# A change to a kernel

A Trainium2 kernel in Tile for eight cores. Each change is traced through the code before it is run; then its result is given, and at the end why.

## The inputs

From the reference program:

~~~python
D_MODEL = 1024
BATCH = 1
SEQ = 256
DEPTH = 2
D_MIX = D_MODEL
N_MIXERS = 4
D_GROUP = D_MIX // N_MIXERS
HEADS_PER_MIXER = 4
HEAD_DIM = D_GROUP // HEADS_PER_MIXER
POOL_WINDOWS = (2, 4, 8, 16)
CONV_WIDTH = 3
CHUNK = 128
D_FF = 2816
D_IN = D_GROUP * 7
SPLITS = tuple(D_GROUP * i for i in (1, 2, 3, 4, 5, 6))
ALPHA = (2 * DEPTH) ** 0.25
BETA = (8 * DEPTH) ** -0.25
LN_EPS = 1e-5
kernel_name = "hybrid_headgroup_fourier_pool_conv_gmlp_encoder"
_drawn_inputs = setup_float32
def setup_float32(seed: int = 0) -> dict:
    key = jax.random.key(0)
    ks = jax.random.split(key, 24)
    L = DEPTH
    def nrm(k, shape, scale):
        return jax.random.normal(k, shape, jnp.float32) * scale
    return {
        "x": nrm(ks[0], (BATCH, SEQ, D_MODEL), 1.0),
        "ffn1_w_gate": nrm(ks[1], (L, D_MODEL, D_FF), D_MODEL ** -0.5),
        "ffn1_w_up": nrm(ks[2], (L, D_MODEL, D_FF), D_MODEL ** -0.5),
        "ffn1_w_down": nrm(ks[3], (L, D_FF, D_MODEL), BETA * D_FF ** -0.5),
        "ln1_g": 1.0 + nrm(ks[4], (L, D_MODEL), 0.05),
        "ln1_b": nrm(ks[5], (L, D_MODEL), 0.02),
        "mix_w_in": nrm(ks[6], (L, D_MODEL, D_IN), D_MODEL ** -0.5),
        "pool_w": nrm(ks[7], (L, HEADS_PER_MIXER, HEAD_DIM, HEAD_DIM), HEAD_DIM ** -0.5),
        "pool_scale": 1.0 + nrm(ks[8], (L, D_GROUP), 0.1),
        "conv_w": nrm(ks[9], (L, CONV_WIDTH, D_GROUP), CONV_WIDTH ** -0.5),
        "gmlp_ln_g": 1.0 + nrm(ks[10], (L, D_GROUP), 0.05),
        "gmlp_ln_b": nrm(ks[11], (L, D_GROUP), 0.02),
        "gmlp_w_s": nrm(ks[12], (L, HEADS_PER_MIXER, CHUNK, CHUNK), CHUNK ** -0.5),
        "gmlp_b_s": 1.0 + nrm(ks[13], (L, HEADS_PER_MIXER, CHUNK), 0.02),
        "mix_w_out": nrm(ks[14], (L, D_MIX, D_MODEL), BETA * D_MIX ** -0.5),
        "ln2_g": 1.0 + nrm(ks[15], (L, D_MODEL), 0.05),
        "ln2_b": nrm(ks[16], (L, D_MODEL), 0.02),
        "ffn2_w_gate": nrm(ks[17], (L, D_MODEL, D_FF), D_MODEL ** -0.5),
        "ffn2_w_up": nrm(ks[18], (L, D_MODEL, D_FF), D_MODEL ** -0.5),
        "ffn2_w_down": nrm(ks[19], (L, D_FF, D_MODEL), BETA * D_FF ** -0.5),
        "ln3_g": 1.0 + nrm(ks[20], (L, D_MODEL), 0.05),
        "ln3_b": nrm(ks[21], (L, D_MODEL), 0.02),
    }
def setup_float32(seed=0):
    import zlib
    import numpy as np
    out = dict(_drawn_inputs(seed))
    spreads = {}
    factors = {'pool_scale': 10.966, 'gmlp_ln_g': 17.499, 'gmlp_ln_b': 43.366, 'gmlp_b_s': 22.001}
    for name, (base, spread) in spreads.items():
        noise = np.random.default_rng([zlib.crc32(name.encode()), seed]).standard_normal(out[name].shape)
        drawn = base * np.exp(spread * noise) if base else spread * noise
        out[name] = __import__('jax').numpy.asarray(drawn.astype(out[name].dtype))
    for name, factor in factors.items():
        out[name] = (out[name] * factor).astype(out[name].dtype)
    return out
def setup_inputs():
    return {k: jnp.asarray(v).astype(jnp.bfloat16) for k, v in setup_float32(0).items()}
~~~

## The kernel

This version passes the check below. Parts that the changes do not touch are left out, as marked.

~~~python
import numpy as np
import ml_dtypes
from concourse import mybir
import concourse.bass as bass
BF = mybir.dt.bfloat16
F32 = mybir.dt.float32
AF = mybir.ActivationFunctionType
ALU = mybir.AluOpType
ENG = mybir.EngineType
DEPTH = 2
D = 1024
FF = 352
FT = ((0, 128), (128, 128), (256, 96))
ALPHA = (2 * DEPTH) ** 0.25
EPS = 1e-5
GROUP = [list(range(8))]
NB = 6
YSPLIT = {(0, 1): 64, (1, 0): 64, (3, 1): 64, (4, 0): 64, (5, 1): 64}
ZSPLIT = {(1, 0): 64, (4, 0): 64}
def input_shard_spec():
    ax = ("core_a", "core_b", "hbm")
    return {
        "ffn1_w_gate": (None, None, ax),
        "ffn1_w_up": (None, None, ax),
        "ffn1_w_down": (None, ax, None),
        "ffn2_w_gate": (None, None, ax),
        "ffn2_w_up": (None, None, ax),
        "ffn2_w_down": (None, ax, None),
    }
# ... lines 30 to 54 left out
def kernel(tc, ins, outs):
    nc = tc.nc
    V, A, G, PE, SP = nc.vector, nc.scalar, nc.gpsimd, nc.tensor, nc.sync
# ... lines 58 to 71 left out
    LNS = ("ln1", "ln2", "ln3")
    with tc.sbuf_pool(name="w", bufs=1) as wp, tc.sbuf_pool(name="xb", bufs=1) as xp, \
            tc.sbuf_pool(name="tmp", bufs=2) as tp, tc.psum_pool(name="ps", bufs=1) as pp:
        def T(shape, dt, name):
            return wp.tile(shape, dt, name=name)
        def psum(shape, dt, tag, bufs, name):
            return pp.tile(shape, dt, tag=tag, bufs=bufs, name=name)
        def gu_bank(shape, name, dt=F32):
            return psum(shape, dt, "gu", 3, name)
        def misc_bank(shape, name, dt=F32):
            return psum(shape, dt, "misc", 3, name)
        state = {"anchor": None}
        def load(dst, src):
            ins_ = SP.dma_start(out=dst, in_=src)
            if state["anchor"] is not None:
                tc.add_manual_dep(
                    ins_.ins, state["anchor"].ins.name,
                    mybir.DependencyInfo(mybir.DependencyClass.Sync, mybir.DependencyReason.DATA), reason="pace")
            return ins_
        identb = T([128, 128], BF, "identb")
# ... lines 92 to 99 left out
        wd = [T([128, 3, D], BF, f"wd{i}") for i in range(4)]
        def ffn_loads(i):
            l, nm = i // 2, ("ffn1", "ffn2")[i % 2]
            g = ins[nm + "_w_gate"][l].rearrange("(k p) f -> p k f", p=128)
            u = ins[nm + "_w_up"][l].rearrange("(k p) f -> p k f", p=128)
            dn = ins[nm + "_w_down"][l]
            r = []
            for k in range(0, 8, 2):
                r.append(lambda k=k: load(wg[i][:, k:k + 2, :], g[:, k:k + 2, :]))
                r.append(lambda k=k: load(wu[i][:, k:k + 2, :], u[:, k:k + 2, :]))
            r.append(lambda: load(wd[i][:, 0, :], dn[0:128, :]))
            r.append(lambda: load(wd[i][:, 1, :], dn[128:256, :]))
            r.append(lambda: load(wd[i][0:96, 2, :], dn[256:352, :]))
            return r
        wap = [T([128, 8, 128], BF, f"wap{l}") for l in range(DEPTH)]
# ... lines 115 to 132 left out
        def mix_loads(l):
            wi = ins["mix_w_in"][l].rearrange("(k p) c -> p k c", p=128)
            wo_d = ins["mix_w_out"][l].rearrange("(m r) d -> m r d", m=4)
            r = []
            r.append(lambda: load(wap[l][:, :, 0:64], wi[:, :, bass.ds(grp * 64, 64)]))
            r.append(lambda: load(wap[l][:, :, 64:128], wi[:, :, bass.ds(grp * 64 + 256, 64)]))
            for q in range(4):
                r.append(lambda q=q: load(wt[l][:, :, 32 * q:32 * q + 32], wi[:, :, bass.ds(pid * 32 + 256 * (q + 2), 32)]))
            for k in range(0, 8, 4):
                r.append(lambda k=k: load(wn[l][:, k:k + 4, 96:352], wi[:, k:k + 4, 1536:1792]))
            for p, m in enumerate((2, 0, 1, 3)):
                r.append(lambda p=p, m=m: load(wo[l][32 * p:32 * p + 32, :],
                                               wo_d[m:m + 1, bass.ds(pid * 32, 32), :].rearrange("o r d -> (o r) d")))
            return r
# ... lines 147 to 178 left out
        small.append((pw[64:128, :, :], ins["pool_w"][:, bass.ds(ggrp, 1), :, bass.ds(gpar * 32, 32)].rearrange("l o c j -> (o c) l j")))
        small.append((psc[64:128, :, :], ins["pool_scale"][None, :, bass.ds(gpid * 32, 32)].to_broadcast([64, DEPTH, 32])))
        for dst, src in small:
            G.dma_start(out=dst, in_=src)
        V.memset(selx[:], 0.0)
        for t in wnf:
            V.memset(t[:, 8 * 352:], 0.0)
        for t in (*wgf, *wuf):
            V.memset(t[:, 8 * FF:8 * FF + 32], 0.0)
        for t in (fold[1], *convd, *qall, *vn, zc, cctm):
            G.memset(t[:], 0.0)
        ml0, ml1 = mix_loads(0), mix_loads(1)
        big = ffn_loads(0) + ml0[:7]
        for i, f in enumerate(big):
            f()
        late = []
        late.append((wsr[:], ins["gmlp_w_s"][:, bass.ds(grp, 1), :, :].rearrange("l o q k -> (o q) l k")))
        late.append((cw[32:64, :, :], ins["conv_w"][:, :, bass.ds(pid * 32, 32)].rearrange("l k c -> c l k")))
        late.append((bse[0:1, :, :], ins["gmlp_b_s"][:, bass.ds(grp, 1), :].rearrange("l o q -> o l q")))
        late.append((gmg[:], ins["gmlp_ln_g"][None, :, bass.ds(pid * 32, 32)].to_broadcast([128, DEPTH, 32])))
        late.append((gmb[:], ins["gmlp_ln_b"][None, :, bass.ds(pid * 32, 32)].to_broadcast([128, DEPTH, 32])))
        queue = [ml0[7]] + [lambda d=d: load(*d) for d in late]
        queue += [lambda: load(dseq[:], dft_seq[:, :].rearrange("(t p) c -> p t c", p=128)),
                 lambda: load(band[:], bands[bass.ds(grp, 1), :, :].rearrange("o (t p) c -> p (o t) c", p=128))]
        queue += ml0[8:] + ffn_loads(1)
        f2 = ffn_loads(2)
        queue += f2 + ml1 + ffn_loads(3)
        def pace(anchor, n):
            state["anchor"] = anchor
            for _ in range(n):
                if queue:
                    queue.pop(0)()
        corrg = [T([128, 2, 384], BF, f"corrg{i}") for i in range(2)]
        corrm = T([128, 512], BF, "corrm")
        lnown = T([128, 12], F32, "lnown")
        def bufs(shape, dt, nm):
            return [[xp.tile(shape, dt, name=f"{nm}{b}{h}") for h in range(2)] for b in range(NB)]
        def two(shape, dt, nm):
            t = [[xp.tile(shape, dt, name=f"{nm}{b}{h}") for h in range(2)] for b in range(2)]
            return [t[b % 2] for b in range(NB)]
        def cut(t, n):
            return [(t[:, 8 * c:8 * c + 8 * n].rearrange("p (r f) -> p r f", r=8), c, n) for c in range(0, 128, n)]
        ysend, yrecv = two([128, 8 * 128], BF, "ys"), bufs([128, 8 * 128], BF, "yr")
        zsend = two([128, 128], BF, "zs")
        zbuf = bufs([128, 8 * 128], BF, "zr")
        ypieces = {(b, h): (cut(ysend[b][h], YSPLIT.get((b, h), 128)), cut(yrecv[b][h], YSPLIT.get((b, h), 128)))
                   for b in range(NB) for h in range(2)}
        zpieces = {(b, h): cut(zbuf[b][h], ZSPLIT.get((b, h), 128)) for b in range(NB) for h in range(2)}
        zrecv = [[zbuf[b][h][:].rearrange("p (r f) -> p r f", r=8) for h in range(2)] for b in range(NB)]
        ssend, srecv = two([128, 2], F32, "ss"), bufs([128, 8, 2], F32, "sr")
        ends = [(0, 0, 128), (1, 0, 64), (1, 64, 64)]
        osend = [xp.tile([n, 128], BF, name=f"os{i}") for i, (h, c, n) in enumerate(ends)]
        orecv = [xp.tile([n, 8, 128], BF, name=f"or{i}") for i, (h, c, n) in enumerate(ends)]
        esend = [xp.tile([n, 2], F32, name=f"es{i}") for i, (h, c, n) in enumerate(ends)]
        erecv = [xp.tile([n, 8, 2], F32, name=f"er{i}") for i, (h, c, n) in enumerate(ends)]
        shared = [t[:] for g_ in (yrecv, zbuf[:NB - 1], srecv[:NB - 1], [orecv, erecv]) for r in g_ for t in r]
        xt0 = xp.tile([128, 8, 256], BF, name="xt0")
        xres = [[xp.tile([128, 128], BF, name=f"xres{p}{h}") for h in range(2)] for p in range(2)]
        rows = [[xp.tile([128, 128], BF, name=f"rows{p}{h}") for h in range(2)] for p in range(2)]
        rbc = [[xp.tile([128, 128], BF, name=f"rbc{p}{h}") for h in range(2)] for p in range(2)]
        rs = [xp.tile([128, 1], F32, name=f"rs{h}") for h in range(2)]
        rsb = [xp.tile([128, 1], BF, name=f"rsb{h}") for h in range(2)]
        epsv = [xp.tile([128, 1], F32, name=f"epsv{h}") for h in range(2)]
        with tc.collective(replica_groups=GROUP, shared_outs=shared, sems=45) as cc, \
                tc.manual_schedule(engines={ENG.PE, ENG.DVE, ENG.Activation, ENG.Pool}):
            sem_i = [0]
            def exchange(dst, src, **kw):
                s = cc.sems[sem_i[0]]
                sem_i[0] += 1
                inc = cc.remote_dma_broadcast_einops(dst, src, remote_sem=s, **kw)
                cc.wait_inc(s, inc, acquire=[dst])
            def all_gather(dst, src):
                exchange(dst, src, repeat="R p f -> S p R f")
            def all_to_all(dst, src):
                exchange(dst, src, rearrange="R p S f -> S p R f")
            def warm_up(n):
                w = misc_bank([128, 512], "wps")
                for i in range(n):
                    PE.matmul(w[:], warm[:, 0:128], warm[:], start=True, stop=True)
            def initial():
                for h in range(2):
                    for kk in range(0, 8, 4):
                        t = misc_bank([128, 4, 128], "tps", BF)
                        for k in range(4):
                            PE.transpose(t[:, k, :], xn[:, h, (kk + k) * 128:(kk + k + 1) * 128], identb[:])
                        if kk:
                            A.activation(xt0[:, kk:kk + 4, 128 * h:128 * h + 128], t[:], AF.Copy)
                        else:
                            V.tensor_copy(xt0[:, kk:kk + 4, 128 * h:128 * h + 128], t[:])
            def prep_own():
                for h in range(2):
                    V.tensor_copy(xres[1][h][:].rearrange("p (o t) -> p o t", o=1), xt0[:, bass.ds(vpid, 1), 128 * h:128 * h + 128])
                o = misc_bank([128, 12], "ops")
                PE.matmul(o[:], lnr[:], ownsel[:], start=True, stop=True)
                V.tensor_copy(lnown[:], o[:])
            def prep_ln():
                t = gu_bank([128, 96], "tps", BF)
                PE.transpose(t[:], lnr[:], identb[0:96, 0:96])
                tv = t[:].rearrange("p (j q l k) -> p j l q k", j=3, q=2, l=DEPTH)
                for l in range(DEPTH):
                    V.tensor_copy(gbx[:, 3 * l:3 * l + 3, :, :], tv[:, :, l])
                V.tensor_copy(selx[:, 0:5, 2:4], ownsel[:, 0:10].rearrange("p (a q) -> p a q", q=2))
                for q in range(2):
                    V.tensor_copy(own_bc[:, q, :], ownsel[:, 10 + q:11 + q].to_broadcast([96, 128]))
            def prep_corrx():
                for a0, n in ((0, 4), (4, 2)):
                    t = psum([128, 4, 128], F32, "y", 2, "cps")
                    for a in range(n):
                        PE.matmul(t[:, a, :], selx[:, a0 + a, :], lnr[:], start=True, stop=True)
                    A.activation(corrx[:, a0:a0 + n, :], t[:, 0:n, :], AF.Copy)
            def prep_mix_small(l):
                if l:
                    G.tensor_copy(fold[l][0:64, 0:64], fold[0][0:64, 0:64])
                G.tensor_tensor(fold[l][64:128, 64:96], pw[64:128, l, :], psc[64:128, l, :], ALU.mult)
            def prep_mix_conv(l):
                cwf = tp.tile([64, 3], F32, name="cwf")
                G.tensor_copy(cwf[32:64, :], cw[32:64, l, :])
                for k in range(3):
                    G.tensor_scalar(convd[l][32:64, k, 0:32], identb[32:64, 32:64], cwf[32:64, k:k + 1], None, ALU.mult)
            class Fold:
                def __init__(self, l, bank):
                    self.l, self.bank = l, bank
                def t(self, kk):
                    t = self.bank([128, 4, 128], "tps", dt=BF)
                    for k in range(4):
                        PE.transpose(t[:, k, :], wap[self.l][:, kk + k, :], identb[:])
                    self.w = tp.tile([128, 4, 128], BF, name="wapt")
                    A.activation(self.w[:], t[:], AF.Copy)
                def m(self, kk):
                    f = self.bank([128, 4, 96], "fps")
                    for k in range(4):
                        PE.matmul(f[:, k, :], self.w[:, k, :], fold[self.l][:], start=True, stop=True)
                    if self.l == 0 and kk:
                        V.tensor_copy(wn[self.l][:, kk:kk + 4, 0:96], f[:])
                    else:
                        A.activation(wn[self.l][:, kk:kk + 4, 0:96], f[:], AF.Copy)
            def prep_mix_ws(l):
                t = psum([128, 128], BF, "y" if l else "misc", 2 if l else 3, "tps")
                PE.transpose(t[:], wsr[:, l, :], identb[:])
                A.activation(wst[l][:], t[:], AF.Copy)
            def y_bank(shape, name):
                return psum(shape, F32, "y", 2, name)
            def down_send(b, h, lhs, rhs, nk, scale, order, banks, mid=None, pre=None):
                src, dst = ypieces[b, h]
                ys = [[banks[2 * i + q]([128, 4, n], "yps") for q in range(2)] for i, (_, c, n) in enumerate(src)]
                first = None
                for k, i in order:
                    if mid is not None and k == nk - 1:
                        mid()
                        mid = None
                    _, c, n = src[i]
                    for q in range(2):
                        for d in range(4):
                            m = PE.matmul(ys[i][q][:, d, :], lhs(k, 4 * q + d), rhs(k)[:, c:c + n], start=(k == 0 and d == 0), stop=(k == nk - 1 and d == 3))
                            first = first or m
                if pre is not None:
                    pre()
                for i, (v, c, n) in enumerate(src):
                    V.tensor_scalar(v[:, 0:4, :], ys[i][0][:], scale, None, ALU.mult)
                    A.activation(v[:, 4:8, :], ys[i][1][:], AF.Copy, scale=scale)
                    all_to_all(dst[i][0], v)
                return first
            class Red:
                def __init__(self, b, h, j, l, corr_prev, end=None):
                    self.b, self.h, self.j, self.l, self.cp, self.end = b, h, j, l, corr_prev, end
                    self.c, self.n = (0, 128) if end is None else ends[end][1:]
                    self.pairs = {}
                def pair(self):
                    for v, c, n in ypieces[self.b, self.h][1]:
                        t = tp.tile([128, 4, n], BF, name=f"pair{n}")
                        V.tensor_tensor(t[:], v[:, 0:4, :], v[:, 4:8, :], ALU.add)
                        self.pairs[c] = t
                def sums(self, send=True, moments=True):
                    b, h, p = self.b, self.h, (self.b + 1) % 2
                    self.z, first = [], None
                    for _, c0, n0 in (zpieces[b, h] if self.end is None else [(None, self.c, self.n)]):
                        z = misc_bank([128, n0], "zps")
                        m = PE.matmul(z[:], identb[:], xres[p][h][:, c0:c0 + n0], start=True, stop=False)
                        first = first or m
                        if self.cp is not None:
                            PE.matmul(z[:], corrx[:, self.cp, :], rows[p][h][:, c0:c0 + n0], start=False, stop=False)
                        ys = [(v, c, n) for v, c, n in ypieces[b, h][1] if c0 <= c < c0 + n0]
                        for v, c, n in ys:
                            v, m = (self.pairs[c], 4) if c in self.pairs else (v, 8)
                            for r in range(m):
                                PE.matmul(z[:, c - c0:c - c0 + n], identb[:], v[:, r, :], start=False, stop=(r == m - 1 and c + n == c0 + n0))
                        self.z.append((z, c0, n0))
                        if self.end is None:
                            A.activation(zsend[b][h][:, c0:c0 + n0], z[:], AF.Copy, scale=lnown[:, self.col():self.col() + 1])
                    self.zb = tp.tile([128, 2, 128], BF, name="zb")
                    if send:
                        self.send()
                    if moments:
                        self.moments()
                    return first
                def col(self):
                    return 4 * self.j + 2 * self.l
                def moments(self):
                    for z, c, n in self.z:
                        A.activation(self.zb[:, 0, c:c + n], z[:], AF.Copy)
                        A.activation(self.zb[:, 1, c:c + n], z[:], AF.Square)
                        if self.end is not None:
                            A.activation(zsend[self.b][self.h][:, c:c + n], z[:], AF.Copy, scale=lnown[:, self.col():self.col() + 1])
                def send(self):
                    b, h = self.b, self.h
                    if self.end is None:
                        for v, c, n in zpieces[b, h]:
                            all_gather(v, zsend[b][h][:, c:c + n])
                def stats(self):
                    b, h, c, n = self.b, self.h, self.c, self.n
                    snd, rcv = (ssend[b][h], srecv[b][h]) if self.end is None else (esend[self.end], erecv[self.end])
                    s = misc_bank([n, 2], "sps")
                    for i in range(2):
                        PE.matmul(s[:, i:i + 1], self.zb[:, i, c:c + n], ones_b[:], start=True, stop=True)
                    V.tensor_copy(snd[:], s[:])
                    all_gather(rcv[:], snd[:])
            def chain_steps(b, h):
                st = tp.tile([128, 2], F32, name="st")
                V.tensor_reduce(st[:], srecv[b][h][:].rearrange("p r s -> p s r"), mybir.AxisListType.X, ALU.add)
                yield
                msq = tp.tile([128, 1], F32, name="msq")
                V.scalar_tensor_tensor(msq[:], st[:, 0:1], st[:, 0:1], epsln[:], ALU.mult, ALU.subtract)
                yield
                var = tp.tile([128, 1], F32, name="var")
                V.tensor_tensor(var[:], st[:, 1:2], msq[:], ALU.subtract)
                G.tensor_tensor(rs[h][:], var[:], mhalf[:], ALU.pow)
                yield
                V.tensor_scalar(lm[h][:, 0:1], st[:, 0:1], -1.0, None, ALU.mult)
                V.tensor_scalar(epsv[h][:], var[:], EPS, None, ALU.mult)
                yield
                V.tensor_tensor(lm[h][:, 1:2], var[:], rs[h][:], ALU.mult)
                V.scalar_tensor_tensor(lm[h][:, 2:3], st[:, 0:1], -1.0, rs[h][:], ALU.mult, ALU.mult)
                V.tensor_copy(rsb[h][:], rs[h][:])
            def run(*gens):
                gens = list(gens)
                while gens:
                    gens = [g for g in gens if next(g, gens) is not gens]
            def chain(b, h):
                run(chain_steps(b, h))
            def chain_bc(b, h):
                p = b % 2
                t = misc_bank([128, 128], "bps")
                first = PE.matmul(t[:], lm[h][:], identb[:], start=True, stop=True)
                A.activation(rows[p][h][:], t[:], AF.Copy)
                t = misc_bank([128, 128], "bps")
                PE.matmul(t[:], rsb[h][:].to_broadcast([128, 128]), identb[:], start=True, stop=True)
                V.tensor_copy(rbc[p][h][:], t[:])
                return first
            def residual(b, h):
                p = b % 2
                V.tensor_tensor(xres[p][h][:], zsend[b][h][:], rbc[p][h][:], ALU.mult)
            class Ffn:
                def __init__(self, b, i):
                    self.b, self.i, self.g, self.ht, self.e = b, i, {}, {}, {}
                def mm(self, h, t, j, ps=None):
                    f0, fn = FT[t]
                    zs = zpieces[self.b - 1, h]
                    ps = range(len(zs)) if ps is None else ps
                    if (h, t) not in self.g:
                        self.g[h, t] = gu_bank([128, 2, 128], "gps")
                    g, w = self.g[h, t], (wgf, wuf)[j][self.i]
                    first = None
                    for i in ps:
                        z, c, n = zs[i]
                        for k in range(8):
                            m = PE.matmul(g[:, j, c:c + n], w[:, k * FF + f0:k * FF + f0 + 128], z[:, k, :], start=(i == 0 and j == 0 and k == 0), stop=False)
                            first = first or m
                    return first
                def gu(self, h, t, ps=None):
                    m = self.mm(h, t, 0, ps)
                    self.mm(h, t, 1, ps)
                    return m
                def corr_mm(self, t, bank=misc_bank):
                    f0 = FT[t][0]
                    c = bank([128, 2, 2], "gbps")
                    first = None
                    for j, w in enumerate((wgf, wuf)):
                        for k in range(8):
                            m = PE.matmul(c[:, j, :], w[self.i][:, k * FF + f0:k * FF + f0 + 128], gbx[:, self.b - 1, :, k], start=(j == 0 and k == 0), stop=(j == 1 and k == 7))
                            first = first or m
                    V.tensor_copy(cct[t][:, :, 0:2], c[:])
                    return first
                def corr_t(self, t0, n):
                    c = psum([128, 2, 2, 128], F32, "y", 2, "cps")
                    for t in range(n):
                        for j in range(2):
                            PE.matmul(c[:, j, t, :], cct[t0 + t][:, j, :], identb[:], start=(t == 0 and j == 0), stop=(t == n - 1 and j == 1))
                    A.activation(corrg[self.b % 2][:, :, 128 * t0:128 * (t0 + n)].rearrange("p j (t c) -> p j t c", c=128), c[:, :, 0:n, :], AF.Copy)
                def prep_corr(self):
                    for t in range(3):
                        self.corr_mm(t)
                    self.corr_t(0, 2)
                    self.corr_t(2, 1)
                def corr(self, h, t):
                    f0, fn = FT[t]
                    p = (self.b - 1) % 2
                    for j in range(2):
                        PE.matmul(self.g[h, t][:, j, :], corrg[self.b % 2][:, j, 128 * t:128 * t + 128], rows[p][h][:], start=False, stop=(j == 1))
                def ep(self, h, t):
                    f0, fn = FT[t]
                    p = (self.b - 1) % 2
                    if h not in self.ht:
                        self.ht[h] = tp.tile([128, 3, 128], BF, name="ht")
                    g = self.g.pop((h, t))
                    tg = tp.tile([128, 128], BF, name=f"tg{t}")
                    tu = tp.tile([128, 128], BF, name=f"tu{t}")
                    sg = tp.tile([128, 128], BF, name=f"sg{t}")
                    V.tensor_tensor(tg[0:fn, :], g[0:fn, 0, :], rbc[p][h][0:fn, :], ALU.mult)
                    A.activation(sg[0:fn, :], tg[0:fn, :], AF.Silu)
                    V.tensor_tensor(tu[0:fn, :], g[0:fn, 1, :], rbc[p][h][0:fn, :], ALU.mult)
                    self.e[t] = (tu, sg)
                def ht_(self, h, t):
                    fn = FT[t][1]
                    tu, sg = self.e.pop(t)
                    V.tensor_tensor(self.ht[h][0:fn, t, :], tu[0:fn, :], sg[0:fn, :], ALU.mult)
                def first_gu(self, h, ks):
                    i = self.i
                    if ks[0] == 0:
                        self.g[h] = [(misc_bank if h else gu_bank)([128, 2, 128], "gps0") for _ in range(3)]
                    for t, (f0, fn) in enumerate(FT):
                        for j in range(2):
                            for k in ks:
                                PE.matmul(self.g[h][t][0:fn, j, :], wg[i][:, k, f0:f0 + fn] if j == 0 else wu[i][:, k, f0:f0 + fn],
                                          xt0[:, k, 128 * h:128 * h + 128], start=(k == 0 and j == 0), stop=(k == 7 and j == 1))
                def first_ep(self, h):
                    ht = tp.tile([128, 3, 128], BF, name="ht")
                    self.ht[h] = ht
                    for t, (f0, fn) in enumerate(FT):
                        sg = tp.tile([128, 128], BF, name=f"sg{t}")
                        g = self.g[h][t]
                        A.activation(sg[0:fn, :], g[0:fn, 0, :], AF.Silu)
                        V.tensor_tensor(ht[0:fn, t, :], g[0:fn, 1, :], sg[0:fn, :], ALU.mult)
                def down(self, h, mid=None, pre=None):
                    ht, i = self.ht[h], self.i
                    if (self.b, h) in YSPLIT:
                        order, banks = ((0, 0), (0, 1), (1, 0), (2, 0), (1, 1), (2, 1)), (y_bank, y_bank, gu_bank, gu_bank)
                    else:
                        order, banks = ((0, 0), (1, 0), (2, 0)), (y_bank, y_bank)
                    return down_send(self.b, h, lambda k, d: wd[i][0:FT[k][1], k, d * 128:(d + 1) * 128],
                                     lambda k: ht[0:FT[k][1], k, :], 3, 0.5 / ALPHA, order, banks, mid, pre)
                def first_half(self, n1, n2, extra, early):
                    p = self.b - 1
                    c0 = chain_steps(p, 0)
                    pace(self.corr_mm(0), n1)
                    next(c0)
                    next(c0)
                    self.corr_mm(1)
                    next(c0)
                    next(c0)
                    self.corr_mm(2)
                    self.corr_t(0, 2)
                    run(c0)
                    early.pair()
                    self.gu(0, 0)
                    chain_bc(p, 0)
                    self.corr_t(2, 1)
                    early.sums()
                    self.mm(0, 1, 0)
                    self.corr(0, 0)
                    self.ep(0, 0)
                    self.mm(0, 1, 1)
                    self.corr(0, 1)
                    early.stats()
                    extra[0]()
                    self.ep(0, 1)
                    self.ht_(0, 0)
                    pace(self.gu(0, 2), n2)
                    self.corr(0, 2)
                    self.ht_(0, 1)
                    self.ep(0, 2)
                    self.mm(1, 0, 0)
                    extra[1]()
                    self.ht_(0, 2)
                    self.down(0, pre=lambda: chain(p, 1))
                    residual(p, 0)
                def second_half(self, red, n1, n2, mid):
                    p = self.b - 1
                    self.mm(1, 0, 1)
                    chain_bc(p, 1)
                    self.mm(1, 1, 0)
                    self.corr(1, 0)
                    self.ep(1, 0)
                    pace(self.mm(1, 1, 1), n1)
                    self.corr(1, 1)
                    mid[0]()
                    self.ep(1, 1)
                    self.ht_(1, 0)
                    self.mm(1, 2, 0)
                    self.ht_(1, 1)
                    red.pair()
                    mid[1]()
                    self.mm(1, 2, 1)
                    self.corr(1, 2)
                    red.sums(moments=False)
                    self.ep(1, 2)
                    red.moments()
                    self.ht_(1, 2)
                    pace(self.down(1, mid=red.stats), n2)
                    residual(p, 1)
                def half(self, h, red, n1, n2, mid=(), pre=None):
                    mid = list(mid)
                    def between():
                        if mid:
                            mid.pop(0)()
                    split = len(zpieces[self.b - 1, h]) > 1
                    if (h, 0) in self.g:
                        pace(self.mm(h, 0, 1), n1)
                    else:
                        pace(self.gu(h, 0, (0,)), n1)
                        chain(self.b - 1, h)
                    if pre is not None:
                        pre()
                    between()
                    self.gu(h, 1, (0,))
                    if split:
                        self.gu(h, 2, (0,))
                        self.gu(h, 0, (1,))
                    chain_bc(self.b - 1, h)
                    if red is not None:
                        red.pair()
                    between()
                    if split:
                        self.gu(h, 1, (1,))
                    up = (1,) if split else (0,)
                    self.mm(h, 2, 0, up)
                    self.corr(h, 0)
                    self.ep(h, 0)
                    self.corr(h, 1)
                    self.mm(h, 2, 1, up)
                    self.corr(h, 2)
                    self.ep(h, 1)
                    self.ht_(h, 0)
                    if red is not None:
                        red.sums(moments=False)
                    self.ep(h, 2)
                    if red is not None:
                        red.moments()
                    self.ht_(h, 1)
                    self.ht_(h, 2)
                    c1 = None
                    if h == 0:
                        self.mm(1, 0, 0)
                        c1 = chain_steps(self.b - 1, 1)
                        for _ in range(4):
                            next(c1)
                    pace(self.down(h, mid=red.stats if red is not None else None), n2)
                    if c1 is not None:
                        run(c1)
                    residual(self.b - 1, h)
            class Mix:
                def __init__(self, b, l):
                    self.b, self.l, self.n, self.t, self.gbu, self.y, self.yt = b, l, {}, {}, {}, {}, {}
                def projt(self, h):
                    l, z = self.l, zrecv[self.b - 1][h]
                    t = gu_bank([128, 128], "tpp") if h == 0 else psum([128, 128], F32, "y", 2, "tpp")
                    first = None
                    for k in range(8):
                        m = PE.matmul(t[:], wt[l][:, k, :], z[:, k, :], start=(k == 0), stop=False)
                        first = first or m
                    self.t[h] = t
                    return first
                def prep_corr(self, ts=range(4), bank=misc_bank):
                    l = self.l
                    c = bank([128, 4, 2], "gbps") if ts[0] == 0 else self.cc
                    self.cc = c
                    for t in ts:
                        for k in range(8):
                            w = wt[l][:, k, :] if t == 0 else wnf[l][:, k * 352 + 128 * (t - 1):k * 352 + 128 * t]
                            PE.matmul(c[:, t, :], w, gbx[:, self.b - 1, :, k], start=(t == 0 and k == 0), stop=(t == ts[-1] and k == 7 and t == 3))
                    return c
                def prep_corr_e(self, c):
                    V.tensor_copy(cctm[:, :, 0, 0:2], c[:])
                def prep_corr_t(self):
                    c = misc_bank([128, 4, 128], "cps")
                    for t in range(4):
                        PE.matmul(c[:, t, :], cctm[:, t, 0, :], identb[:], start=(t == 0), stop=(t == 3))
                    A.activation(corrm[:], c[:], AF.Copy)
                def projn(self, h, ks=range(8)):
                    l, z = self.l, zrecv[self.b - 1][h]
                    n = gu_bank([128, 352], "nps") if ks[0] == 0 else self.n[h]
                    first = None
                    for k in ks:
                        m = PE.matmul(n[:], z[:, k, :], wn[l][:, k, :], start=(k == 0), stop=False)
                        first = first or m
                    self.n[h] = n
                    return first
                def ep_mm(self, h):
                    l, p = self.l, (self.b - 1) % 2
                    PE.matmul(self.n[h][:], rows[p][h][:], corrm[:, 128:480], start=False, stop=True)
                    PE.matmul(self.t[h][:], corrm[:, 0:128], rows[p][h][:], start=False, stop=True)
                def ep(self, h):
                    l, p = self.l, (self.b - 1) % 2
                    n, t = self.n.pop(h), self.t.pop(h)
                    bst = tp.tile([128, 6], F32, name="bst")
                    V.bn_stats(bst[:], n[:, 96:352])
                    A.activation(qall[h][:, 32:416].rearrange("p (a c) -> p a c", c=128)[:, :, 0:32],
                                 n[:, 0:96].rearrange("p (a c) -> p a c", c=32), AF.Copy, scale=rs[h][:])
                    tt = tp.tile([128, 128], BF, name=f"tt{h}")
                    mv = tp.tile([128, 2], F32, name="mv")
                    if h:
                        V.tensor_tensor(tt[:], t[:], rbc[p][h][:], ALU.mult)
                    yield
                    V.bn_aggr(mv[:], bst[:])
                    yield
                    ve = tp.tile([128, 1], F32, name="ve")
                    V.tensor_tensor(ve[:], mv[:, 1:2], epsv[h][:], ALU.add)
                    fv = tp.tile([128, 1], F32, name="fv")
                    G.tensor_tensor(fv[:], ve[:], mhalf[:], ALU.pow)
                    yield
                    if not h:
                        V.tensor_tensor(tt[:], t[:], rbc[p][h][:], ALU.mult)
                    hs = tp.tile([64, 128], BF, name="hs")
                    A.activation(hs[32:64, :], tt[64:96, :], AF.Copy)
                    vt = tp.tile([128, 32], F32, name="vt")
                    V.scalar_tensor_tensor(vt[:], n[:, bass.ds(vpid * 32 + 96, 32)], mv[:, 0:1], gmg[:, l, :], ALU.subtract, ALU.mult)
                    yield
                    V.tensor_tensor(zc[32:64, 1 + 128 * h:129 + 128 * h], tt[32:64, :], hs[32:64, :], ALU.mult)
                    V.scalar_tensor_tensor(vn[h][:, 96:128], vt[:], fv[:], gmb[:, l, :], ALU.mult, ALU.add)
                    yield
                    G.memset(tt[32:64, :], 1.0)
                    G.memset(tt[64:96, :], 1.0)
                    self.gbu[h] = tt
                def fill_bank(self, late=False):
                    self.fb = gu_bank([128, 512], "fps2") if late else psum([128, 512], F32, "y", 2, "fps2")
                def fill(self, n):
                    for i in range(n):
                        PE.matmul(self.fb[:], warm[:, 0:128], warm[:], start=True, stop=True)
                def out_a(self, h, s):
                    l = self.l
                    c = slice(128 * h, 128 * h + 128)
                    if s == 0:
                        self.y[h] = misc_bank([128, 128], "yp")
                        PE.matmul(self.y[h][:], e_bs[:], bse[:, l, :], start=True, stop=False)
                    y = self.y[h]
                    PE.matmul(y[:], qall[s][:, 0:128], dseq[:, s, 128 * h:128 * h + 128], start=False, stop=False)
                    PE.matmul(y[:], qall[s][:, 128:256], dseq[:, s, 256 + 128 * h:384 + 128 * h], start=False, stop=False)
                    PE.matmul(y[:], qall[s][:, 224:352], band[:, s, c], start=False, stop=False)
                def out_b(self, h):
                    l, y = self.l, self.y[h]
                    for k in range(3):
                        PE.matmul(y[:], convd[l][:, k, :], zc[:, k + 128 * h:k + 128 * h + 128], start=False, stop=False)
                    PE.matmul(y[:], vn[h][:], wst[l][:], start=False, stop=True)
                    yt = tp.tile([128, 128], BF, name="yt")
                    V.tensor_tensor(yt[:], y[:], self.gbu[h][:], ALU.mult)
                    self.yt[h] = yt
                def down(self, h):
                    l, yt = self.l, self.yt[h]
                    n = len(ypieces[self.b, h][0])
                    return down_send(self.b, h, lambda k, d: wo[l][:, d * 128:(d + 1) * 128], lambda k: yt[:], 1, 1.0 / ALPHA,
                                     [(0, i) for i in range(n)], (gu_bank, misc_bank) if h else (y_bank, y_bank, gu_bank, gu_bank))
            warm_up(5)
            initial()
# ... lines 731 to 739 left out
            f0.first_gu(1, (6, 7))
            f0.first_ep(1)
            f0.down(0)
            prep_mix_small(0)
            prep_own()
            fd = Fold(0, misc_bank)
            fd.t(0)
            pace(f0.down(1), 1)
            fd.m(0)
            prep_ln()
            fd.t(4)
            r0, pend = Red(0, 0, 0, 0, None), Red(0, 1, 0, 0, None)
            mx = Mix(1, 0)
            pace(r0.sums(), 5)
            mx.prep_corr((0, 2), gu_bank)
            fd.m(4)
            pend.sums(False)
            r0.stats()
            pend.send()
            cc_ = mx.prep_corr((1, 3))
            b = 1
            for l in range(DEPTH):
                if l:
                    mx = Mix(b, l)
                if l:
                    cc_ = mx.prep_corr()
                pace(mx.projt(0), l or 9)
                c0, c1 = chain_steps(b - 1, 0), chain_steps(b - 1, 1)
                if l == 0:
                    mx.prep_corr_e(cc_)
                    pend.stats()
                    mx.prep_corr_t()
                    prep_mix_ws(0)
                next(c0)
                if l:
                    mx.prep_corr_e(cc_)
                    run(c0)
                else:
                    run(c0)
                    run(c1)
                if l:
                    mx.prep_corr_t()
                    pend.sums()
                    mx.projn(0, range(5))
                    pend.stats()
                    chain_bc(b - 1, 0)
                    mx.projn(0, range(5, 8))
                    mx.fill_bank()
                    mx.ep_mm(0)
                    e0, e1 = mx.ep(0), mx.ep(1)
                    pace(mx.projt(1), 4)
                    c1 = chain_steps(b - 1, 1)
                    for g in (e0, c1, c1, e0, c1, e0, c1, e0):
                        next(g)
                    run(c1)
                    run(e0)
                    mx.projn(1, range(7))
                    chain_bc(b - 1, 1)
                    mx.projn(1, (7,))
                else:
                    prep_mix_conv(0)
                    mx.projn(0)
                    chain_bc(b - 1, 0)
                    mx.fill_bank()
                    pace(mx.projt(1), 3)
                    mx.ep_mm(0)
                    e0, e1 = mx.ep(0), mx.ep(1)
                    for _ in range(3):
                        next(e0)
                    pace(mx.projn(1, range(4)), 2)
                    chain_bc(b - 1, 1)
                    next(e0)
                    mx.projn(1, range(4, 8))
                mx.ep_mm(1)
                for _ in range(3):
                    next(e1)
                run(e0)
# ... lines 817 to 819 left out
                if l:
                    mx.fill(2)
                else:
                    prep_corrx()
                mx.out_a(0, 1)
                mx.out_a(1, 1)
                mx.out_b(0)
                mx.out_b(1)
                mx.down(0)
                mx.down(1)
                if not l:
                    prep_mix_conv(1)
# ... lines 832 to 836 left out
                if l:
                    f.corr_mm(0, y_bank)
                mx.fill(2)
                if not l:
                    f.corr_mm(0, y_bank)
                ra.sums()
                f.corr_mm(1, y_bank)
                rb.sums(False)
                ra.stats()
                rb.send()
                f.corr_mm(2, y_bank)
                if not l:
                    prep_mix_small(1)
                b += 1
                pend = None
                prev = DEPTH + l
                blocks = [(2 * l + 1, 2, l)]
                if l + 1 < DEPTH:
                    blocks.append((2 * l + 2, 0, l + 1))
                for n, (i, j, ll) in enumerate(blocks):
                    last = i == 3
                    extra = [] if n else [lambda: f.corr_t(0, 2), lambda: f.corr_t(2, 1)]
                    if len(blocks) > 1 and n == 1:
                        fd = Fold(l + 1, misc_bank)
                        extra = [lambda: fd.t(0), lambda: fd.m(0), lambda: fd.t(4), lambda: (fd.m(4), prep_mix_ws(l + 1))]
                    if n:
                        f.first_half(4, 4, extra, pend)
                    else:
                        f.half(0, None, 8, 2, extra[:2], rb.stats)
                    red = Red(b, 0, j, ll, prev, 0 if last else None)
                    if n:
                        f.second_half(red, 8, 2, extra[2:])
                    else:
                        f.half(1, red, 4, 0, extra[2:])
                    pend = Red(b, 1, j, ll, prev, 1 if last else None)
                    prev = DEPTH * j + ll
                    b += 1
                    if n + 1 < len(blocks):
                        f = Ffn(b, blocks[n + 1][0])
            gb_bc = xp.tile([128, 2, 128], F32, name="gb_bc")
            t = misc_bank([128, 2, 128], "tps")
            for q in range(2):
                PE.matmul(t[:, q, :], own_bc[:, q, :], lnr[:], start=(q == 0), stop=(q == 1))
            A.activation(gb_bc[:], t[:], AF.Copy)
            def finish(e):
                h, c, n = ends[e]
                zt = gu_bank([n, 128], "ops")
                PE.matmul(zt[:], zsend[NB - 1][h][:, c:c + n], identb[:], start=True, stop=True)
                yield
                st = tp.tile([128, 2], F32, name="st")
                V.tensor_reduce(st[0:n, :], erecv[e][:].rearrange("p r s -> p s r"), mybir.AxisListType.X, ALU.add)
                yield
                msq = tp.tile([128, 1], F32, name="msq")
                V.scalar_tensor_tensor(msq[0:n, :], st[0:n, 0:1], st[0:n, 0:1], epsln[0:n, :], ALU.mult, ALU.subtract)
                yield
                var = tp.tile([128, 1], F32, name="var")
                V.tensor_tensor(var[0:n, :], st[0:n, 1:2], msq[0:n, :], ALU.subtract)
                rstd = tp.tile([128, 1], F32, name="rstd")
                G.tensor_tensor(rstd[0:n, :], var[0:n, :], mhalf[0:n, :], ALU.pow)
                nm = tp.tile([128, 1], F32, name="nm")
                V.tensor_scalar(nm[0:n, :], st[0:n, 0:1], -1.0, None, ALU.mult)
                yield
                w = tp.tile([128, 128], F32, name="wl")
# ... lines 900 to 904 left out
            mx.fill(3)
            r1, r2 = pend, Red(pend.b, 1, pend.j, pend.l, pend.cp, 2)
            r1.sums()
            r2.sums()
            r1.stats()
            r2.stats()
            all_gather(orecv[0][:], osend[0][:])
            f1, f2 = finish(1), finish(2)
            for f in (f1, f2):
                for _ in range(4):
                    next(f)
            for e, f in ((1, f1), (2, f2)):
                run(f)
                all_gather(orecv[e][:], osend[e][:])
            for e, (h, c, n) in enumerate(ends):
                o = SP.dma_start(out=out[0, 128 * h + c:128 * h + c + n, :], in_=orecv[e][:].rearrange("p r c -> p (r c)"))
                if e == 0:
                    tc.add_manual_dep(o.ins, state["last"].ins.name,
                                      mybir.DependencyInfo(mybir.DependencyClass.Sync, mybir.DependencyReason.DATA), reason="pace")
~~~

## The check

Each version is built for the chip and then run in the instruction-level simulator with its race detector on. The run must end, and the outputs must be finite and agree with the reference within bounds. A version can fail by a data race, a semaphore race, a deadlock, NaN or inf, wrong values, a read of memory that it has not written, or a refusal by the build. The simulator fills memory that was never written with NaN and refuses most reads of bytes that still belong to an earlier tile. Tile gives a tile its slot at its first write; tiles of one tag take their slots in the order in which the code first writes them, while other ready work may be reordered; a deadlock over slots is found when the kernel is built.

## Change 1, to the kernel above

~~~diff
--- before.py
+++ after.py
@@ -202,7 +202,8 @@
                  lambda: load(band[:], bands[bass.ds(grp, 1), :, :].rearrange("o (t p) c -> p (o t) c", p=128))]
         queue += ml0[8:] + ffn_loads(1)
         f2 = ffn_loads(2)
-        queue += f2 + ml1 + ffn_loads(3)
+        f3 = ffn_loads(3)
+        queue += f2 + ml1[:8] + f3[:6] + ml1[8:] + f3[6:]
         def pace(anchor, n):
             state["anchor"] = anchor
             for _ in range(n):
@@ -519,7 +520,7 @@
                 def first_half(self, n1, n2, extra, early):
                     p = self.b - 1
                     c0 = chain_steps(p, 0)
-                    pace(self.corr_mm(0), n1)
+                    self.corr_mm(0)
                     next(c0)
                     next(c0)
                     self.corr_mm(1)
@@ -529,7 +530,7 @@
                     self.corr_t(0, 2)
                     run(c0)
                     early.pair()
-                    self.gu(0, 0)
+                    pace(self.gu(0, 0), n1)
                     chain_bc(p, 0)
                     self.corr_t(2, 1)
                     early.sums()
@@ -555,25 +556,24 @@
                     p = self.b - 1
                     self.mm(1, 0, 1)
                     chain_bc(p, 1)
-                    self.mm(1, 1, 0)
+                    pace(self.mm(1, 1, 0), n1)
                     self.corr(1, 0)
+                    mid[0]()
                     self.ep(1, 0)
-                    pace(self.mm(1, 1, 1), n1)
+                    self.mm(1, 1, 1)
                     self.corr(1, 1)
-                    mid[0]()
                     self.ep(1, 1)
                     self.ht_(1, 0)
                     self.mm(1, 2, 0)
                     self.ht_(1, 1)
                     red.pair()
-                    mid[1]()
                     self.mm(1, 2, 1)
                     self.corr(1, 2)
                     red.sums(moments=False)
                     self.ep(1, 2)
                     red.moments()
                     self.ht_(1, 2)
-                    pace(self.down(1, mid=red.stats), n2)
+                    pace(self.down(1, mid=lambda: (mid[1](), red.stats())), n2)
                     residual(p, 1)
                 def half(self, h, red, n1, n2, mid=(), pre=None):
                     mid = list(mid)
@@ -763,7 +763,7 @@
                     mx = Mix(b, l)
                 if l:
                     cc_ = mx.prep_corr()
-                pace(mx.projt(0), l or 9)
+                pace(mx.projt(0), 4 if l else 9)
                 c0, c1 = chain_steps(b - 1, 0), chain_steps(b - 1, 1)
                 if l == 0:
                     mx.prep_corr_e(cc_)
@@ -787,7 +787,7 @@
                     mx.fill_bank()
                     mx.ep_mm(0)
                     e0, e1 = mx.ep(0), mx.ep(1)
-                    pace(mx.projt(1), 4)
+                    pace(mx.projt(1), 5)
                     c1 = chain_steps(b - 1, 1)
                     for g in (e0, c1, c1, e0, c1, e0, c1, e0):
                         next(g)
@@ -860,12 +860,12 @@
                         fd = Fold(l + 1, misc_bank)
                         extra = [lambda: fd.t(0), lambda: fd.m(0), lambda: fd.t(4), lambda: (fd.m(4), prep_mix_ws(l + 1))]
                     if n:
-                        f.first_half(4, 4, extra, pend)
+                        f.first_half(2, 6, extra, pend)
                     else:
                         f.half(0, None, 8, 2, extra[:2], rb.stats)
                     red = Red(b, 0, j, ll, prev, 0 if last else None)
                     if n:
-                        f.second_half(red, 8, 2, extra[2:])
+                        f.second_half(red, 6, 0, extra[2:])
                     else:
                         f.half(1, red, 4, 0, extra[2:])
                     pend = Red(b, 1, j, ll, prev, 1 if last else None)
~~~

### Trace

1. Hunks in order.
- H1: `queue` order; half of `f3` (`wg[3]`, `wu[3]`) moves ahead of `ml1[8:]` (`wo[1]`).
- H2, H3: in `first_half`, `pace(..., n1)` moves from `corr_mm(0)` to `gu(0, 0)`.
- H4: in `second_half`, `pace` and `mid[0]` (`fd.t(4)`, tags misc, `wapt`) move earlier; `mid[1]` (`fd.m(4)` on misc, `prep_mix_ws(1)` on tag y) moves inside `down(1)`.
- H5, H6: layer-1 mixer pace counts 1→4 and 4→5.
- H7: counts `first_half(2, 6)`, `second_half(red, 6, 0)`.

2. List sizes. `ffn_loads`: 8 gate/up loads (k pairs 0, 2, 4, 6, gate then up) plus 3 down = 11. `mix_loads`: 2 `wap` + 4 `wt` + 2 `wn` + 4 `wo` = 12. Queue positions: `ml0[7]` 1, late 2-6, `dseq`/`band` 7-8, `ml0[8:]` 9-12, `ffn_loads(1)` 13-23, `f2` 24-34. Old tail: `ml1` 35-46, `f3` 47-57. New tail: `ml1[:8]` 35-42, `f3[:6]` 43-48, `wo[1]` 49-52, `f3[6:]` 53-57. Total 57 both ways.

3. Printed pace counts, old. Layer 0: 1, 5, 9, 3, 2 = 20; `half(0, None, 8, 2)` 30; `half(1, red, 4, 0)` 34; `first_half(4, 4)` 42; `second_half(8, 2)` 52; layer 1: 1 + 4 = 57. This equals the queue length exactly. Lines 731-739, 817-819 and 832-836 are left out; any pace there only pops earlier, the same in both versions before position 34.

4. New counts. 34 on entry to `first_half`; +2 = 36 after `gu(0, 0)`; +6 = 42 after `gu(0, 2)`; +6 = 48 at `mm(1, 1, 0)`; +0; +4 = 52 after `projt(0)`; +5 = 57 after `projt(1)`. The sum is 57, so the queue drains.

5. Is every load traced before its first reader?
- `f2` (`wg[2]`, `wu[2]`, `wd[2]`): popped by 34, before `corr_mm(0)` of `first_half` reads `wgf[2]`. Removing that pace costs nothing there.
- `wap[1]` (35, 36): popped after `gu(0, 0)`; reader `extra[0]()` = `fd.t(0)` comes after `early.stats()`, later in the same function.
- `wt[1]`, `wn[1][..., 96:352]` (37-42): readers `mx.prep_corr()`, `projt`, `projn` in layer 1.
- `wo[1]` (49-52): popped after `projt(0)`; reader `mx.down(0)`.
- `f3[6:]` (k 6:8 and `wd[3]`, 53-57): popped after `projt(1)`; first reader `f.corr_mm(0, y_bank)` follows `mx.down(1)`.
All writes precede reads in trace order. Each anchor is a matmul traced before the loads paced behind it, so the manual dependency forms no cycle.

6. `mid[0]` = `fd.t(4)`, now after `corr(1, 0)`. It takes a misc tile and `wapt` (tp, 2 slots). Misc tiles before it: two `bps` of `chain_bc(p, 1)`, read at once by the ACT copy into `rows` and the `tensor_copy` into `rbc`. With 3 slots it reuses an older tile whose readers are already traced. The first `wapt` was consumed by `fd.m(0)` in `first_half`. Its start-flagged transposes land in a misc bank, apart from the open gu groups. Nothing blocks here.

7. `mid[1]`, first part: `fd.m(4)` reads `self.w` from step 6; no third `wapt` exists in between. Misc order becomes `tps`, `zps` (`red.sums`), `fps`, `sps` (`red.stats`). `zps` is read by the `zsend` copy and `red.moments()`, both traced before `down(1)`. `fps` takes the third slot, `sps` the slot of `tps`, freed by its ACT copy. `wn[1][:, 4:8, 0:96]` is still written before layer 1 reads it.

8. `mid[1]`, second part: `prep_mix_ws(l + 1)` with l + 1 = 1 runs `psum([128, 128], BF, "y" if l else "misc", 2 if l else 3, "tps")`: tag y, 2 slots. In the old place no y tile is live: those of `down(0)` were evacuated in `first_half`. Which y tiles are live at the new place?

9. Value of `self.b`. `b = 1`, `b += 1` gives 2 for block n = 0; after it `b += 1` and `f = Ffn(b, ...)` give 3. So `down(1)` sees key (3, 1), and `YSPLIT` holds `(3, 1): 64`. The split branch applies: order `((0, 0), (0, 1), (1, 0), (2, 0), (1, 1), (2, 1))`, banks `(y_bank, y_bank, gu_bank, gu_bank)`. `ys[0][0]`, `ys[0][1]` are tag y; `ys[1][0]`, `ys[1][1]` are tag gu.

10. The loop in `down_send`, nk = 3.
- (0, 0): first writes of `ys[0][0]` and `ys[0][1]`; both y slots are taken.
- (0, 1): two gu tiles.
- (1, 0): accumulates into the y tiles.
- (2, 0): `k == nk - 1`, so `mid()` runs before these matmuls. `fd.m(4)` proceeds; then `PE.transpose(t[:], wsr[:, l, :], identb[:])` first-writes a third y tile.
Both y tiles are written before the transpose in trace order, so they hold the two slots.

11. What frees a y slot? `ys[0][0]` is released after `V.tensor_scalar(v[:, 0:4, :], ys[i][0][:], ...)`, `ys[0][1]` after `A.activation(v[:, 4:8, :], ys[i][1][:], ...)`. Both reads depend on the (2, 0) matmuls, which are traced after the transpose. Those matmuls have no data dependency on the transpose, so a freely ordering scheduler could run them first. The region, however, sits under `tc.manual_schedule(engines={ENG.PE, ENG.DVE, ENG.Activation, ENG.Pool})`, which names PE; its body is not printed, and the trace-order interleaving of the whole kernel is written for a schedule that keeps code order on those engines. The Trainium skill, page "TensorE: Matmul & The Clock Gate", states that matmuls start and end in program order, only weight loads being pulled ahead, and that a transpose is a matmul. With code order on PE the cycle is: transpose waits for a y slot; the slot waits for the evacuation; the evacuation waits for the (2, 0) matmuls; those stand behind the transpose.

12. Could the tag hold more than two? Every y allocation passes `bufs` 2, and gu 3 + misc 3 + y 2 = 8 banks fill PSUM. The old `mid=red.stats` used only `misc_bank`, whose slot was freed by readers traced earlier, so it never asked for a third y tile.

13. Remaining places. H5 and H6 change only counts in layer 1, covered in steps 4 and 5. No `exchange` call is added or removed, so the semaphore indices keep their order. `pace(..., 0)` only sets the anchor.

14. Weighing. The load reordering closes with every write traced before its reader, and the misc moves close on three slots. The one fault is the y-tagged tile of `prep_mix_ws(1)`, requested while both y slots are held by open accumulation groups whose remaining matmuls follow it on PE. It does not depend on timing and would be met when the kernel is built, before any value is computed. The residual chance of a pass lies in the scheduler moving the transpose behind the (2, 0) matmuls. The forecast is a deadlock over the y slots.

Verdict before the run: it deadlocks (chance of passing: 9 in 100).

### Result

The version deadlocked.

~~~text
concourse.bass_interp.DeadlockException: Deadlock detected!
Tile tps_1785 (needed by I-1786, InstMatmult from kernel.py::318) is waiting for a slot of tag 'y' of pool 'ps' (bufs=2); all of that tag's slots are held by yps_1751, yps_1752.
If the tiles on a line above must be live at the same time, raise bufs= for their tag or give some of them another tag.
Core 0, ins I-1787, InstActivation from kernel.py::319 deadlocked waiting for instruction I-1786, InstMatmult from kernel.py::318 to complete in instruction I-1787
Core 0, ins I-1789, InstMatmult from kernel.py::393 deadlocked waiting for instruction I-1786, InstMatmult from kernel.py::318 to start in instruction I-1789
Core 0, ins I-1790, InstMatmult from kernel.py::393 deadlocked waiting for instruction I-1789, InstMatmult from kernel.py::393 to start in instruction I-1790
Core 0, ins I-1791, InstTensorCopy from kernel.py::394 deadlocked waiting for instruction I-1789, InstMatmult from kernel.py::393 to complete in instruction I-1791
Core 0, ins I-1791, InstTensorCopy from kernel.py::394 deadlocked waiting for instruction I-1790, InstMatmult from kernel.py::393 to complete in instruction I-1791
Core 0, ins I-1792, InstRemoteDMABroadcastHostgenTriggerAnt from kernel.py::249 deadlocked waiting for instruction I-1791, InstTensorCopy from kernel.py::394 to complete in instruction I-1792
Core 0, ins I-1793, InstRemoteWaitInc from kernel.py::250 deadlocked waiting for instruction I-1792, InstRemoteDMABroadcastHostgenTriggerAnt from kernel.py::249 to complete in instruction I-1793
Core 0, ins I-1794, InstMatmult from kernel.py::333 deadlocked waiting for instruction I-1790, InstMatmult from kernel.py::393 to start in instruction I-1794
Core 0, ins I-1795, InstMatmult from kernel.py::333 deadlocked waiting for instruction I-1794, InstMatmult from kernel.py::333 to start in instruction I-1795
Core 0, ins I-1796, InstMatmult from kernels/tile_own_4dd6bd80
~~~

## Trying a fix

Steps 8 to 11 found it: tps_1785, transposed by I-1786, needs y while yps_1751 and yps_1752 hold both slots. I-1794, a down matmul, queues behind stats' I-1789 and I-1790. The transpose needs another bank: misc's earlier tiles have readers already traced. The message is cut.

~~~diff
--- before.py
+++ after.py
@@ -315,5 +315,5 @@
                         A.activation(wn[self.l][:, kk:kk + 4, 0:96], f[:], AF.Copy)
             def prep_mix_ws(l):
-                t = psum([128, 128], BF, "y" if l else "misc", 2 if l else 3, "tps")
+                t = misc_bank([128, 128], "tps", BF)
                 PE.transpose(t[:], wsr[:, l, :], identb[:])
                 A.activation(wst[l][:], t[:], AF.Copy)
~~~

The misc order becomes the `fd.t(4)` tile, `zps`, `fps`, the `wsr` transpose, `sps`. The transpose can reuse the first slot and `sps` the `zps` slot; both tiles have all their readers traced before `down(1)`. PSUM stays at eight banks, and layer 0 already used misc. The remaining risk is a fault in the reordered loads that the deadlock hid, or in left-out lines. Counts and readers traced so far agree, so a pass is likely. Chance of passing: 88 in 100.

The patched version passed the check.

The pass confirms that the slot deadlock is gone and that no second fault showed in the check; the patched version was not run on a chip. The patch cures the fault for the check. Both halves of `mid[1]` stay inside `down(1)` and no part of the change is taken back; the transpose now shares misc's three slots. No other printed callback run inside `down_send` allocates a y tile.

## Why change 1 failed

The rule, from the message: a tag with `bufs=2` holds two live tiles. A slot comes free only after its tile's last use, and here the last uses, the evacuations, need matmuls that stand behind the transpose on PE.

The same allocation stands in the passing kernel. There `mid[1]()` ran before `down(1)` had written any y tile, and those of `down(0)` had their evacuations traced in `first_half`.

On a chip. The build stops while the instructions are being ordered, so no program exists and nothing reaches a chip.

The trace in hindsight. Steps 8 to 11 decided it, and they hold: tag y with two slots, both written at (0, 0), and the transpose traced before the (2, 0) matmuls. Step 11 left open the unprinted behaviour of `tc.manual_schedule`; the message settles it, since its PE instructions wait for each other's start in code order, which also removes step 14's residual chance of reordering. Step 3 assumed that any pace in the left-out lines only pops loads earlier; the patched version, which differs from the failing one only in `prep_mix_ws`, passed, and this supports the load checks of steps 4 and 5 in the simulator.

To carry over. When a callback is moved into the middle of an open PSUM accumulation under a manual PE schedule, list the tag of every PSUM tile it allocates, through all helper calls. Count the slots of that tag already held by tiles whose last readers, or the matmuls that those readers need, stand behind the callback's instructions on an engine.
